# A change to a kernel

A Trainium2 kernel in raw Bass. Each change is traced through the code before it is run; then its result is given, and at the end why.

## The inputs

From the reference program:

~~~python
D_MODEL = 1024
BATCH = 1
SEQ = 256
DEPTH = 2
N_A_LAYERS = DEPTH // 2
N_B_LAYERS = DEPTH - N_A_LAYERS
D_FF = ((8 * D_MODEL // 3) + 127) // 128 * 128
CONV_WIDTH = 31
HEAD_DIM = 128
N_HEADS = D_MODEL // HEAD_DIM
MOBA_BLOCK = 256
MOBA_TOPK = 3
Q_CHUNK = 32
RMS_EPS = 1e-6
LN_EPS = 1e-5
MACARON_WEIGHT = 0.5
NEG_INF = -1e30
GRID_W = 64
NORM_EPS = 1e-6
NA_HEADS = 8
NA_HEAD_DIM = 64
NA_WIDTH = NA_HEADS * NA_HEAD_DIM
NA_KH_MAX = 8
NA_KW = 16
SSD_D_INNER = D_MODEL
SSD_HEAD_DIM = 64
SSD_HEADS = SSD_D_INNER // SSD_HEAD_DIM
SSD_GROUPS = 4
SSD_STATE = 128
SSD_CONV = 4
SSD_CHUNK = 128
SSD_CONV_DIM = SSD_D_INNER + 2 * SSD_GROUPS * SSD_STATE
DT_MIN = 0.001
DT_MAX = 0.1
EVEN_SPLITS = [NA_WIDTH, 2 * NA_WIDTH, 3 * NA_WIDTH,
               3 * NA_WIDTH + SSD_D_INNER,
               3 * NA_WIDTH + SSD_D_INNER + SSD_CONV_DIM]
EVEN_IN_WIDTH = 3 * NA_WIDTH + SSD_D_INNER + SSD_CONV_DIM + 2 * SSD_HEADS
EVEN_MIX_WIDTH = NA_WIDTH + SSD_D_INNER
def setup_inputs(seed=0):
    out = dict(first_inputs(seed))
    for name, value in second_inputs(seed + 1).items():
        if name != "x":
            out[name + "_2"] = value
    return out
def setup_inputs(seed=0):
    import zlib
    import numpy as np
    out = dict(_drawn_inputs(seed))
    spreads = {}
    factors = {'ffn_norm_post': 3.133,
     'kv_norm': 3.862,
     'even_mix_norm_2': 4.556,
     'na_q_norm_2': 8.0,
     'na_k_norm_2': 8.0,
     'na_rel_bias_2': 8.0,
     'ssd_conv_b_2': 8.0,
     'ssd_D_2': 200.0,
     'ssd_out_norm_2': 6.736,
     'odd_mix_norm_2': 8.0,
     'gqa_q_norm_2': 8.0,
     'gqa_k_norm_2': 8.0,
     'ffn_norm_2': 5.234}
    for name, (base, spread) in spreads.items():
        noise = np.random.default_rng([zlib.crc32(name.encode()), seed]).standard_normal(out[name].shape)
        drawn = base * np.exp(spread * noise) if base else spread * noise
        out[name] = __import__('jax').numpy.asarray(drawn.astype(out[name].dtype))
    for name, factor in factors.items():
        out[name] = (out[name] * factor).astype(out[name].dtype)
    return out
~~~

## The kernel

This version passes the check below. Parts that the changes do not touch are left out, as marked.

~~~python
from contextlib import ExitStack
import numpy as np
import concourse.bass as bass
from concourse import mybir
F32 = mybir.dt.float32
F32R = mybir.dt.float32r
ACT = mybir.ActivationFunctionType
ALU = mybir.AluOpType
AX = mybir.AxisListType
D = 1024
FF = 2816
NJ = FF // 256
# ... lines 13 to 148 left out
STAGES = ("a", "conv", "b", "c", "attn", "d", "even", "e", "odd", "f")
# ... lines 150 to 152 left out
ENTRY = {"a": "pre00", "conv": "mixpre0", "b": "pre01", "c": "pre10", "attn": "kv", "d": "pre11", "even": "evenmix",
         "e": "ffn0", "odd": "oddmix", "f": "ffn1"}
AFTER = {s: ENTRY[q] for s, q in zip(STAGES, STAGES[1:])}
# ... lines 156 to 182 left out
        self.engine, self.seen = engine, {}
    def wait_ge(self, steps, *step):
        if isinstance(self.engine, Silent):
            return
        n = steps.at[step]
        if self.seen.get(steps, 0) < n:
            self.engine.wait_ge(steps.sem, n)
            self.seen[steps] = n
# ... lines 191 to 195 left out
def build(nc, x_in, w_in, rows_in, small_in, cols_in, bias_in, taps_in, rpb_in, cst_in, out):
    ctx = ExitStack()
    with ctx:
# ... lines 199 to 204 left out
        ps = ctx.enter_context(nc.psum_tensor("ps", [128, 4096], F32))
        def bank(b, n=1):
            return ps[:, 512 * b:512 * (b + n)]
# ... lines 208 to 212 left out
        xTh = sb("xTh", [128, 8, 2, 128], F32R)
        xTl = sb("xTl", [128, 8, 2, 128], F32R)
# ... lines 215 to 221 left out
        mhalf = sb("mhalf", [128, 8])
        ones2 = sb("ones2", [2, 128], F32R)
        stats = {}
        def stat(name, n=1):
            if name not in stats:
                stats[name] = (sum(k for _, k in stats.values()), n)
            a, n = stats[name]
            assert a + n <= 512
            return st[:, a:a + n]
# ... lines 231 to 317 left out
        with ExitStack() as ph:
            od = Room()
            od.qg = sb("qg", [128, 2, D], F32, ph)
# ... lines 321 to 323 left out
            od.vg = sb("vg", [128, 2, 256], F32, ph)
            od.kg = sb("kg", [128, 2, 256], F32, ph)
# ... lines 326 to 334 left out
        multiplied = steps("multiplied")
        projected, tail = steps("projected"), steps("tail")
        flipped, turned = steps("flipped"), steps("turned")
        formed = steps("formed")
        scored, valued = steps("scored"), steps("valued")
        squared, act_hi, silu, hT_hi = steps("squared"), steps("act_hi"), steps("silu"), steps("hT_hi")
        kept, exped, copied = steps("kept"), steps("exped"), steps("copied")
        act_lo, hT_lo, scaled, added, product = steps("act_lo"), steps("hT_lo"), steps("scaled"), steps("added"), steps("product")
        peaked, weighed, convolved, roped, made = steps("peaked"), steps("weighed"), steps("convolved"), steps("roped"), steps("made")
        mean, rstd, pooled = steps("mean"), steps("rstd"), steps("pooled")
# ... lines 345 to 351 left out
        def split_of(p):
            return (lo_pool, p) if (p,) in lo_pool.at else (lo, p)
        def hi_part(p, k):
            return wh[:, p % RING, :].rearrange("p (k n) -> p k n", k=k)
        def lo_part(p, k):
            return wl[:, p % RAW, :].rearrange("p (k n) -> p k n", k=k)
        def halves(b, n=4):
            return bank(b).rearrange("p (k n) -> p k n", k=n)
        GROUPS = (2, 3, 0, 1)
        def M_of(u, r):
            return ev.xc[:, 4 * (u % 2) + 2 * r:4 * (u % 2) + 2 * r + 2, :].rearrange("p c (u n) -> p (c u) n", u=2)
# ... lines 363 to 369 stand in the diff
        def hood_P(i):
            a = (8, 12, 4)[i % 3]
            return ev.xc[:, a:a + 4, :].rearrange("p (t h) n -> p t h n", t=2)
        def hood_PT(i):
# ... lines 374 to 382 left out
        def used(p):
            return (multiplied, p) if (p,) in multiplied.at else (multiplied, p + 1)
# ... lines 385 to 398 left out
            def fill(self, most, done):
                while most and self.room(done):
                    self.need(self.next + 1)
                    most -= 1
            def need(self, upto):
                while self.next < upto:
                    self.split(self.next)
                    self.next += 1
        def tensor_program(pe, on):
            emptied = {}
            def clear(*banks):
                for b in banks:
                    for s in emptied.pop(b, ()):
                        on.wait_ge(*s)
            def mm(o, lhs, rhs, start, stop):
                return pe.matmul(o, lhs, rhs, start=start, stop=stop, skip_group_check=False)
            def mm3(o, lh, ll, rh, rl, start, stop):
                mm(o, lh, rh, start, False)
                mm(o, lh, rl, False, False)
                return mm(o, ll, rh, False, stop)
# ... lines 419 to 422 left out
            def project(name, p, t, b, emptied_by, act=(xTh, xTl), bias=None, mid=None):
                on.wait_ge(act_lo, name, t, 1)
# ... lines 425 to 428 left out
                for half in range(2):
                    on.wait_ge(*split_of(p + half))
                    H, L = hi_part(p + half, 4), lo_part(p + half, 4)
# ... lines 432 to 435 left out
                    if t == 1:
                        m.then_inc(*multiplied(p + half))
                    elif half == 1:
                        m.then_inc(*projected(p))
                    if half == 0 and mid:
                        mid()
            def project_t(name, p, act, b0, emptied_by, mid=None):
                on.wait_ge(act_lo, name, 0, 1)
                on.wait_ge(act_lo, name, 1, 1)
                on.wait_ge(*split_of(p))
                on.wait_ge(*split_of(p + 1))
                for n in range(4):
# ... lines 448 to 452 left out
                    for kk in range(8):
                        H, L = hi_part(p + kk // 4, 4), lo_part(p + kk // 4, 4)
# ... lines 455 to 464 left out
            def down(stage, p, t, lhs, first, last, emptied_by, mid=None):
# ... lines 466 to 468 left out
                H, L = hi_part(p, 2), lo_part(p, 2)
# ... lines 470 to 482 left out
            def turn_in(name, t):
                on.wait_ge(ident_in)
                on.wait_ge(scaled, name, t)
                for b in range(2):
                    clear(6 + b)
                    transposes(6 + b, [xn[:, t, 512 * b + 128 * k:512 * b + 128 * k + 128] for k in range(4)]).then_inc(*flipped(name, t, b))
                    emptied[6 + b] = [(act_lo, name, t, b)]
            def post_step(stage, t):
                return (product, "post", stage, t) if stage in POST else (added, stage, t)
# ... lines 492 to 543 left out
            def conv():
# ... lines 545 to 603 left out
                for t in range(2):
                    for q in range(4):
# ... lines 606 to 613 left out
                        H, L = hi_part(p, 2), lo_part(p, 2)
# ... lines 615 to 701 left out
            def even():
# ... lines 703 to 778 left out
                def turn_ssd(l):
                    on.wait_ge(made, "ssd_out", l)
                    b0 = 2 if l else 6
                    for b in range(2):
                        clear(b0 + b)
                        transposes(b0 + b, [xn[:, l, 512 * b + 128 * k:512 * b + 128 * k + 128] for k in range(4)]).then_inc(*flipped("ssd", l, b))
                        emptied[b0 + b] = [(act_lo, "ssd", l, b)]
                def scores(i):
# ... lines 787 to 794 left out
                    m.then_inc(*scored("hood", i))
                    emptied[6] = emptied[7] = [(weighed, "hood", i, 1)]
                def turn(i, kk):
# ... lines 798 to 804 left out
                    m.then_inc(*turned("hood", i, kk))
                    emptied[b] = [(copied, "hood", i, kk)]
                def values(i):
# ... lines 808 to 813 left out
                    m.then_inc(*valued("hood", i))
                    emptied[5] = [(act_lo, "ohood", i)]
                def out_ssd(q, t, mid=None):
                    on.wait_ge(act_lo, "ssd", t, 1)
                    down("even", p0 + 18 + q, t, lambda k: (xTh[:, 2 * q + k, t, :], xTl[:, 2 * q + k, t, :]), q == 0, False, None, mid)
                def out_hood(q, t):
                    on.wait_ge(act_lo, "ohood", 2 * q + 1)
                    down("even", p0 + 22 + q, t, lambda k: (ev.oTh[:, 2 * q + k, t, :], ev.oTl[:, 2 * q + k, t, :]), False, q == 1, post_step("even", t))
# ... lines 822 to 827 left out
                on.wait_ge(act_lo, "evenmix", 1, 1)
# ... lines 829 to 865 left out
                crossing(1)
                qk_turn(1, 1, 6)
                decays(5)
                outputs(4)
# ... lines 870 to 904 stand in the diff
            def odd():
                p0 = FIRST["odd"]
# ... lines 907 to 914 stand in the diff
                    transposes(6 + t, [od.kd[:, t, k, :, :].rearrange("p a d -> p (a d)") for k in range(4)]).then_inc(*flipped("kg", t))
                    emptied[6 + t] = [(copied, "kTg", t)]
                def q_turn(j, t):
                    on.wait_ge(roped, "qg", j, t)
                    b = gqa_turn_bank(j, t)
# ... lines 920 to 1007 stand in the diff
            ffn("b")
            ffn("c")
            attn()
            ffn("d")
            even()
            ffn("e")
            odd()
            ffn("f")
        def xn_free(stage, t):
            return {"conv": (act_lo, "convout", t, 1), "attn": (flipped, "mixpre1", t, 1), "even": (flipped, "ssd", t, 1)}.get(
                stage, (flipped, ENTRY[stage], t, 1))
        def tmp_free(stage, t):
            before = [q for q in STAGES[:STAGES.index(stage)] if q in POST]
            if t:
                return (squared, AFTER[stage], 0) if AFTER[stage] in LATE else (added, stage, 0)
            return (squared, ENTRY[stage], 1) if ENTRY[stage] in LATE else (added, before[-1], 1)
        def summed(stage, t):
            return (multiplied, FIRST[stage] + PIECES[stage] - 1) if t else (tail, stage)
# ... lines 1026 to 1031 left out
        def scalar_program(act, on):
            def split(p):
# ... lines 1034 to 1036 left out
                act.activation(wh[:, p % RING, :], raw[:, p % RAW, :], ACT.Copy).then_inc(*hi(p))
            ring = Ring(split)
            def norm_stat(name, stage, t):
# ... lines 1040 to 1047 left out
                act.activation(tmp[:, :] if name in LATE else xn[:, t, :], x[:, t, :], ACT.Square, accum_out=stat(("pre", name, t))).then_inc(*squared(name, t))
            def post_stat(stage, t):
# ... lines 1050 to 1052 left out
                act.activation(tmp[:, :], bank(2 * t, 2), ACT.Square, accum_out=stat(("post", stage, t))).then_inc(*squared("post", stage, t))
            def turn_in(name, t, dst=xTh, free=None):
                for b in range(2):
                    on.wait_ge(flipped, name, t, b)
                    if free:
                        on.wait_ge(*free)
                    act.activation(dst[:, 4 * b:4 * b + 4, t, :], halves(6 + b), ACT.Copy).then_inc(*act_hi(name, t, b))
# ... lines 1060 to 1066 left out
            def tables(j):
                if j == 2:
                    on.wait_ge(const_in["dft"])
                    act.activation(cv.dfh[:, :], cv.df[:, :], ACT.Copy).then_inc(*copied("dft"))
                    on.wait_ge(taps_in_)
                    act.activation(cv.th[:, :], cv.taps[:, :], ACT.Copy).then_inc(*copied("taps"))
                i = j - 2
                if i < 8:
                    on.wait_ge(bias_in_[max(0, i // 2 - 1)])
                    act.activation(cv.bhl[:, 512 * i:512 * i + 512], bias_row_of(i), ACT.Copy).then_inc(*copied("bias", i))
                n = j - 4
                if 0 <= n < 4:
# ... lines 1079 to 1083 left out
                    act.activation(cv.W[:, 2 * part, u], src, ACT.Copy).then_inc(*copied("spectra", n))
            def ffn(f, free, beside=None):
                r, name, p0 = rooms[f], ENTRY[f], FIRST[f]
                def gate(j, t):
                    on.wait_ge(*filled(ffn_cols(f, j), t))
                    if j >= 2:
                        on.wait_ge(turned, f, j - 2, 0)
                    on.wait_ge(rstd, name, t)
                    act.activation(r.sg[:, j % 2, t, :], bank(ffn_bank(j, t))[:, 0:256], ACT.Silu, scale=stat(("r", name, t))).then_inc(*silu(f, j, t))
                def turn(j, ts):
                    b = turn_bank(j, ts[0])
                    on.wait_ge(turned, f, j, ts[0])
                    if j >= 2:
                        on.wait_ge(multiplied, ffn_rows(f, j - 2))
                    u = slice(ts[0], ts[-1] + 1)
                    src = bank(b).rearrange("p (f t n) -> p f t n", f=2, t=2)[:, :, u, :]
                    act.activation(r.hTh[:, j % 2, :, u, :], src, ACT.Copy).then_inc(*hT_hi(f, j, ts[0]))
# ... lines 1101 to 1237 left out
                def turn(i):
                    s = i % 2
                    for kk in range(2):
                        first = 128 if W[0] <= 128 * kk else 0
                        on.wait_ge(turned, tag, i, kk)
                        if i >= 2:
                            on.wait_ge(valued, tag, i - 2)
                        act.activation(r.PT[:, s, kk, :, first:256], halves(4 + kk, 2)[:, :, first:256], ACT.Copy).then_inc(*copied(tag, i, kk))
# ... lines 1246 to 1308 left out
            def even():
# ... lines 1310 to 1389 left out
                def group_squares(l):
                    ss = stat(("ssd", l), 4)
                    on.wait_ge(made, "ssd_gate", l)
                    for g in range(4):
                        a = act.activation(ev.zs[:, l, 256 * g:256 * g + 256], xn[:, l, 256 * g:256 * g + 256], ACT.Square, accum_out=ss[:, g:g + 1])
                    a.then_inc(*squared("ssd", l))
                def turn_ssd(l):
                    for b in range(2):
                        on.wait_ge(flipped, "ssd", l, b)
                        on.wait_ge(multiplied, p0 + 17)
                        act.activation(xTh[:, 4 * b:4 * b + 4, l, :], halves((2 if l else 6) + b), ACT.Copy).then_inc(*act_hi("ssd", l, b))
# ... lines 1401 to 1408 left out
                def turn(i, kk):
                    on.wait_ge(turned, "hood", i, kk)
                    if i >= 2:
                        on.wait_ge(valued, "hood", i - 2)
                    else:
                        on.wait_ge(weighed, "ssd", 7, 1)
                        on.wait_ge(formed, "off", 1)
                    act.activation(hood_PT(i)[:, kk, :, :], halves(hood_bank(i, kk), 2), ACT.Copy).then_inc(*copied("hood", i, kk))
                def values(i):
                    on.wait_ge(valued, "hood", i)
                    on.wait_ge(squared, "ssd", 1)
                    act.activation(ev.oTh[:, i, :, :], bank(5)[:, 0:256].rearrange("p (t n) -> p t n", t=2), ACT.Copy).then_inc(*act_hi("ohood", i))
                on.wait_ge(cols_in_)
                on.wait_ge(act_lo, "evenmix", 0, 1)
                act.activation(ev.wdh[:, :, :], wd, ACT.Copy).then_inc(*copied("wd"))
# ... lines 1424 to 1435 left out
                act.activation(ev.dtT[:, :], bank(2)[0:32, 0:256], ACT.Copy).then_inc(*copied("dtT"))
# ... lines 1437 to 1489 left out
                decays(3)
                qk_turn(1, 0, 7)
                ring.fill(1, p0 + 16)
                v_part(1)
# ... lines 1494 to 1530 stand in the diff
                ring.fill(1, p0 + 23)
                seam("even", 1, p0 + 24)
            def odd():
                p0 = FIRST["odd"]
                r = rooms["odd"]
                def kv_stat(t):
                    on.wait_ge(*filled(p0, t))
                    head_stat(od.kg[:, t, :].rearrange("p (h d) -> p h d", d=64), bank(2 * t)[:, 0:256], 4, "kg", t)
                def v_copy(t):
                    on.wait_ge(made, "kg", t)
                    act.activation(od.vg[:, t, :], bank(2 * t)[:, 256:512], ACT.Copy).then_inc(*copied("vg", t))
                def k_copy(t):
                    on.wait_ge(flipped, "kg", t)
                    act.activation(od.kTg[:, :, 128 * t:128 * t + 128], halves(6 + t), ACT.Copy).then_inc(*copied("kTg", t))
                def q_stat(j, t):
                    n = 2 * j + t
                    on.wait_ge(*filled(p0 + 2 + 2 * j, t))
                    if n:
                        on.wait_ge(peaked, "qg", (n - 1) // 2, (n - 1) % 2)
                    head_stat(od.sq[:, :].rearrange("p (h d) -> p h d", d=64), bank((1, 3, 0, 1)[n]), 8, "qg", j, t)
                def q_turn(j, t):
                    on.wait_ge(flipped, "qg", j, t)
                    act.activation(od.qTg[:, 4 * j:4 * j + 4, 128 * t:128 * t + 128], halves(gqa_turn_bank(j, t)), ACT.Copy).then_inc(*copied("qTg", j, t))
                def scores(i):
                    for hh in range(2):
                        a, rr = 12 * (i % 3) + 6 * hh, gqa_root(2 * i + hh)
                        on.wait_ge(peaked, "gqa", i, hh)
                        if i >= 3:
                            on.wait_ge(turned, "gqa", i - 3, 1)
                        for t in range(2):
# ... lines 1561 to 1628 stand in the diff
                seam("odd", 1, p0 + 10)
            norm_stat("pre00", None, 0)
            turn_in("pre00", 0)
            ring.fill(2, 0)
# ... lines 1633 to 1636 left out
            ffn("b", (multiplied, FIRST["conv"] + 11))
            ffn("c", input_free("b"))
            attn()
            ffn("d", (multiplied, FIRST["attn"] + 15))
            even()
            ffn("e", (multiplied, FIRST["even"] + 23))
            odd()
            ffn("f", (multiplied, FIRST["odd"] + 9))
        def vector_program(dve, on):
            TT, TS, STT = dve.tensor_tensor, dve.tensor_scalar, dve.scalar_tensor_tensor
            def split(p):
                on.wait_ge(hi, p)
                TT(wl[:, p % RAW, :], raw[:, p % RAW, :], wh[:, p % RING, :].bitcast(F32), ALU.subtract).then_inc(*lo(p))
            ring = Ring(split)
            def pre_scale(name, stage, t, of=None):
# ... lines 1652 to 1663 left out
                else:
                    STT(xn[:, t, :], x[:, t, :], stat(("r", of or name, t)), gain(name), ALU.mult, ALU.mult).then_inc(*scaled(name, t))
            def post_scale(stage, t):
# ... lines 1667 to 1676 left out
                STT(tmp[:, :], bank(2 * t, 2), stat(("r", "post", stage, t)), gain(POST[stage]), ALU.mult, ALU.mult).then_inc(*product("post", stage, t))
                on.wait_ge(product, "post", stage, t)
                TT(x[:, t, :], x[:, t, :], tmp[:, :], ALU.add).then_inc(*added(stage, t))
            def turn_in(name, t, dst=(xTh, xTl)):
                for b in range(2):
                    on.wait_ge(act_hi, name, t, b)
                    u = slice(4 * b, 4 * b + 4)
                    TT(dst[1][:, u, t, :], halves(6 + b), dst[0][:, u, t, :].bitcast(F32), ALU.subtract).then_inc(*act_lo(name, t, b))
# ... lines 1685 to 1693 left out
            def tables(j):
                if j == 2:
                    on.wait_ge(copied, "dft")
                    TT(cv.dfl[:, :], cv.df[:, :], cv.dfh[:, :].bitcast(F32), ALU.subtract).then_inc(*made("dft"))
                    on.wait_ge(copied, "taps")
                    TT(cv.tl[:, :], cv.taps[:, :], cv.th[:, :].bitcast(F32), ALU.subtract).then_inc(*made("taps"))
                i = j - 2
                if i < 8:
                    row, both = bias_row_of(i), cv.bhl[:, 512 * i:512 * i + 512]
                    on.wait_ge(copied, "bias", i)
                    TT(row, row, both.bitcast(F32), ALU.subtract).then_inc(*made("bias_lo", i))
# ... lines 1705 to 1713 left out
                def turn(j, ts):
                    u = slice(ts[0], ts[-1] + 1)
                    src = bank(turn_bank(j, ts[0])).rearrange("p (f t n) -> p f t n", f=2, t=2)[:, :, u, :]
                    on.wait_ge(hT_hi, f, j, ts[0])
                    TT(r.hTl[:, j % 2, :, u, :], src, r.hTh[:, j % 2, :, u, :].bitcast(F32), ALU.subtract).then_inc(*hT_lo(f, j, ts[0]))
# ... lines 1719 to 1859 left out
            def attention(tag, stage, n_pairs, M, W, oT, pool, bias, done, beside):
                r = rooms[stage]
                def scale(i):
# ... lines 1863 to 1947 left out
            def even():
# ... lines 1949 to 2048 left out
                def skipped(l):
# ... lines 2050 to 2073 left out
                def turn_ssd(l):
                    for b in range(2):
                        on.wait_ge(act_hi, "ssd", l, b)
                        u = slice(4 * b, 4 * b + 4)
                        TT(xTl[:, u, l, :], halves((2 if l else 6) + b), xTh[:, u, l, :].bitcast(F32), ALU.subtract).then_inc(*act_lo("ssd", l, b))
# ... lines 2079 to 2096 left out
                def divide(i):
                    P, a = hood_P(i), 12 * (i % 3)
                    for t in range(2):
                        n = a + 6 * t
                        on.wait_ge(exped, "hood", i, t)
# ... lines 2102 to 2106 left out
                def values(i):
                    on.wait_ge(act_hi, "ohood", i)
                    TT(ev.oTl[:, i, :, :], bank(5)[:, 0:256].rearrange("p (t n) -> p t n", t=2), ev.oTh[:, i, :, :].bitcast(F32), ALU.subtract).then_inc(*act_lo("ohood", i))
                on.wait_ge(copied, "wd")
                TT(ev.wdl[:, :, :], wd, ev.wdh[:, :, :].bitcast(F32), ALU.subtract).then_inc(*made("wd"))
# ... lines 2112 to 2164 left out
                qk_scale(1, 1)
                ring.fill(1, p0 + 15)
                steps_x(3)
                weigh(3)
                ring.fill(1, p0 + 16)
# ... lines 2170 to 2176 stand in the diff
                weigh(5)
# ... lines 2178 to 2199 stand in the diff
                divide(3)
# ... lines 2201 to 2208 stand in the diff
                ring.fill(1, p0 + 23)
                seam("even", 1, p0 + 24)
            def odd():
                p0 = FIRST["odd"]
                r = rooms["odd"]
                def tables_of_gains():
                    on.wait_ge(const_in["cs"])
                    on.wait_ge(small_in_)
                    on.wait_ge(act_lo, "oddmix", 0, 1)
                    for m, name in enumerate(("gq", "gk")):
                        g64 = small[:, SMALL[name][0]:SMALL[name][0] + 64]
                        turned64 = bass.AP(tensor=g64.tensor, offset=g64.offset + 1, ap=[list(g64.ap[0]), [0, 2], [2, 32], [-1, 2]])
                        TT(od.gcs[:, m, 0, :, :], od.cs[:, 0, :, :], spread(g64, 1, 2), ALU.mult)
                        v = TT(od.gcs[:, m, 1, :, :].rearrange("p t (m u) -> p t m u", u=2),
                               od.cs[:, 1, :, :].rearrange("p t (m u) -> p t m u", u=2), turned64, ALU.mult)
                    v.then_inc(*made("gcs"))
                before = []
                def rope(m, src, n, t, dst, *name):
# ... lines 2227 to 2229 left out
                    if before:
                        on.wait_ge(roped, *before[-1])
                    before.append(name)
                    TT(b.rearrange("p h (m u) -> p h m u", u=2), sw, spread(od.gcs[:, m, 1, t, :].rearrange("p (m u) -> p m u", u=2), 1, n), ALU.mult)
                    TT(a, src, spread(od.gcs[:, m, 0, t, :], 1, n), ALU.mult).then_inc(*made("rope", *name))
# ... lines 2235 to 2237 left out
                    v.then_inc(*roped(*name))
                def k_part(t):
                    dst = od.kg[:, t, :].rearrange("p (h d) -> p h d", d=64)
                    head_sum(dst, 4, "kg", t)
                def k_rope(t):
                    dst = od.kg[:, t, :].rearrange("p (h d) -> p h d", d=64)
                    head_scale(dst, bank(2 * t)[:, 0:256], 4, "kg", t)
                    on.wait_ge(made, "kg", t)
                    rope(1, dst, 4, t, [od.kd[:, t, :, 0, :], od.kd[:, t, :, 1, :]], "kg", t)
                def q_rope(j, t):
                    b = (1, 3, 0, 1)[2 * j + t]
# ... lines 2249 to 2259 stand in the diff
                        TT(r.sm[:, a:a + 2], r.sm[:, a:a + 2], gqa_root(2 * i + hh), ALU.mult).then_inc(*peaked("gqa", i, hh))
                def scale(i):
                    for hh in range(2):
                        a = 12 * (i % 3) + 6 * hh
                        on.wait_ge(exped, "gqa", i, hh)
                        dve.reciprocal(r.sm[:, a + 4:a + 6], r.sm[:, a + 2:a + 4]).then_inc(*made("rc", "gqa", i, hh))
                        on.wait_ge(made, "rc", "gqa", i, hh)
                        for t in range(2):
                            P = r.sc[:, i % 3, t, hh, :]
                            v = TS(P, P, r.sm[:, a + 4 + t:a + 5 + t], None, ALU.mult)
# ... lines 2270 to 2323 stand in the diff
                seam("odd", 1, p0 + 10)
            pre_scale("pre00", None, 0)
            turn_in("pre00", 0)
            ring.fill(2, 0)
            pre_scale("pre00", None, 1)
# ... lines 2329 to 2339 left out
            odd()
            ffn("f")
        def gpsimd_program(pool, on):
            def root(name, ss, mul, add, n=1, to=None):
# ... lines 2344 to 2346 left out
                on.wait_ge(pooled, "mhalf")
                pool.tensor_tensor(r, v, mhalf[:, 0:n], ALU.pow).then_inc(*rstd(*name))
# ... lines 2349 to 2366 left out
            def even():
                on.wait_ge(act_lo, "evenmix", 0, 1)
                pool.memset(ev.xp[:, :, 0:2], 0.0)
                pool.memset(ev.xp[:, :, 258:260], 0.0).then_inc(*pooled("xp"))
                def qk_root(j, t):
                    mul, add = (1.0 / 64, 1e-6) if j else (1.0, 64e-6)
                    on.wait_ge(peaked, "qk", j, t)
                    root(("qk", j, t), stat(("ss", "qk", j, t), 8), mul, add, 8)
                def group_root(l):
                    on.wait_ge(squared, "ssd", l)
                    root(("ssd", l), stat(("ssd", l), 4), 1.0 / 256, 1e-6, 4)
# ... lines 2378 to 2383 left out
                seam("even")
            def odd():
                def head_root(name, n):
                    on.wait_ge(peaked, *name)
                    mul, add = (1.0 / 64, 1e-6) if name[0] == "kg" else (1.0, 64e-6)
# ... lines 2389 to 2396 stand in the diff
                seam("odd")
            pool.memset(mhalf[:, :], -0.5).then_inc(*pooled("mhalf"))
            for t in range(2):
                pre_root("pre00", t)
# ... lines 2401 to 2408 left out
            odd()
        def sync_program(sp, on):
# ... lines 2411 to 2461 left out
            on.wait_ge(act_lo, "kv", 0, 1)
# ... lines 2463 to 2469 left out
            on.wait_ge(act_lo, "evenmix", 0, 1)
# ... lines 2471 to 2502 left out
        for program, engine in programs:
# ... lines 2504 to 2525 left out
~~~

## The check

Each version is built for the chip and then run in the instruction-level simulator with its race detector on. The run must end, and the outputs must be finite and agree with the reference within bounds. A version can fail by a data race, a semaphore race, a deadlock, NaN or inf, wrong values, a read of memory that it has not written, or a refusal by the build. The simulator fills memory that was never written with NaN and refuses most reads of bytes that still belong to an earlier tile.

## Change 1, to the kernel above

~~~diff
--- before.py
+++ after.py
@@ -363,7 +363,9 @@
         def xe_of(l):
             return ev.xc[:, 12 - 4 * l:16 - 4 * l, :].rearrange("p c n -> p (c n)")
         def gqa_turn_bank(j, t):
-            return 7 if j else 6 + t
+            return 2 + t if j else 6 + t
+        def gqa_bank(i, kk):
+            return 4 + kk if i == 7 else 6
         def gqa_root(h):
             a = 2 * (h % 8)
             return stat(("r", "qg", h // 8), 16)[:, a:a + 2]
@@ -870,35 +872,36 @@
                 decays(6)
                 outputs(5)
                 turn_ssd(0)
-                out_ssd(0, 0)
                 decays(7)
                 outputs(6)
-                out_ssd(1, 0)
+                out_ssd(0, 0)
                 scores(0)
                 outputs(7)
+                out_ssd(1, 0)
+                scores(1)
                 out_ssd(2, 0)
-                scores(1)
+                turn(0, 0)
+                scores(2)
+                turn(0, 1)
+                turn_ssd(1)
                 out_ssd(3, 0)
-                turn(0, 0)
-                turn(0, 1)
-                scores(2)
-                turn_ssd(1)
+                turn(1, 0)
                 values(0)
-                turn(1, 0)
+                turn(1, 1)
                 out_ssd(0, 1)
-                turn(1, 1)
                 scores(3)
+                turn(2, 0)
+                values(1)
+                turn(2, 1)
                 out_ssd(1, 1)
-                values(1)
-                turn(2, 0)
-                turn(2, 1)
                 out_hood(0, 0)
                 values(2)
                 turn(3, 0)
                 turn(3, 1)
                 out_ssd(2, 1)
                 values(3)
-                out_ssd(3, 1, lambda: out_hood(1, 0))
+                out_ssd(3, 1)
+                out_hood(1, 0)
                 out_hood(0, 1)
                 turn_in(AFTER["even"], 0)
                 out_hood(1, 1)
@@ -907,8 +910,8 @@
                 r = rooms["odd"]
                 def kv_part(t):
                     project("oddmix", p0, t, 2 * t, (copied, "vg", t))
-                def q_part(j, t, mid=None):
-                    project("oddmix", p0 + 2 + 2 * j, t, (1, 3, 0, 1)[2 * j + t], (roped, "qg", j, t), mid=mid)
+                def q_part(t, mid=None):
+                    project("oddmix", p0 + 2, t, 1 + 2 * t, (roped, "qg", 0, t), mid=mid)
                 def kv_turn(t):
                     on.wait_ge(roped, "kg", t)
                     clear(6 + t)
@@ -920,88 +923,119 @@
                     clear(b)
                     transposes(b, [od.qg[:, t, 512 * j + 128 * k:512 * j + 128 * k + 128] for k in range(4)]).then_inc(*flipped("qg", j, t))
                     emptied[b] = [(copied, "qTg", j, t)]
+                def q_quarter(t, n):
+                    p = p0 + 4 + n // 2
+                    on.wait_ge(*split_of(p))
+                    if n == 0:
+                        clear(t)
+                        emptied[t] = [(roped, "qg", 1, t)]
+                    H, L = hi_part(p, 4), lo_part(p, 4)
+                    for k in range(2 * (n % 2), 2 * (n % 2) + 2):
+                        kk = 4 * (n // 2) + k
+                        m = mm3(bank(t), xTh[:, kk, t, :], xTl[:, kk, t, :], H[:, k, :], L[:, k, :], kk == 0, kk == 7)
+                    if t and n % 2:
+                        m.then_inc(*multiplied(p))
+                    elif n == 3:
+                        m.then_inc(*projected(p0 + 4))
                 def scores(i):
                     on.wait_ge(copied, "kTg", 1)
                     on.wait_ge(copied, "qTg", i // 4, 1)
-                    for hh in range(2):
-                        clear(4 + hh)
-                        u = slice(64 * hh, 64 * hh + 64)
-                        for t in range(2):
+                    clear(4, 5)
+                    for t in range(2):
+                        for hh in range(2):
+                            u = slice(64 * hh, 64 * hh + 64)
                             m = mm(bank(4 + hh)[:, 256 * t:256 * t + 256], od.qTg[u, i, 128 * t:128 * t + 128], od.kTg[u, i // 2, :], True, True)
-                        m.then_inc(*scored("gqa", i, hh))
-                        emptied[4 + hh] = [(exped, "gqa", i, hh)]
+                    m.then_inc(*scored("gqa", i))
+                    emptied[4], emptied[5] = [(exped, "gqa", i, 0)], [(exped, "gqa", i, 1)]
                 def turn(i, kk):
                     on.wait_ge(made, "gqa", i)
-                    clear(6)
+                    b = gqa_bank(i, kk)
+                    clear(b)
                     for hh in range(2):
                         for t in range(2):
-                            m = pe.transpose(bank(6)[:, 256 * hh + 128 * t:256 * hh + 128 * t + 128],
+                            m = pe.transpose(bank(b)[:, 256 * hh + 128 * t:256 * hh + 128 * t + 128],
                                              r.sc[:, i % 3, t, hh, 128 * kk:128 * kk + 128], ident[:, :])
                     m.then_inc(*turned("gqa", i, kk))
-                    emptied[6] = [(copied, "gqa", i, kk)]
+                    emptied[b] = [(copied, "gqa", i, kk)]
                 def values(i):
-                    clear(7)
-                    for hh in range(2):
-                        for kk in range(2):
-                            on.wait_ge(copied, "gqa", i, kk)
-                            m = mm(bank(7)[64 * hh:64 * hh + 64, 0:256], od.vg[:, kk, 64 * (i // 2):64 * (i // 2) + 64],
+                    if i == 0:
+                        clear(7)
+                    elif i >= 2:
+                        on.wait_ge(act_lo, "ogqa", i - 2)
+                    for kk in range(2):
+                        on.wait_ge(copied, "gqa", i, kk)
+                        for hh in range(2):
+                            m = mm(bank(7)[64 * hh:64 * hh + 64, 256 * (i % 2):256 * (i % 2) + 256], od.vg[:, kk, 64 * (i // 2):64 * (i // 2) + 64],
                                    r.PT[:, i % 2, kk, hh, :], kk == 0, kk == 1)
                     m.then_inc(*valued("gqa", i))
                     emptied[7] = [(act_lo, "ogqa", i)]
-                def out(q, t, mid=None):
-                    on.wait_ge(act_lo, "ogqa", 2 * q + 1)
-                    down("odd", p0 + 6 + q, t, lambda k: (xTh[:, 2 * q + k, t, :], xTl[:, 2 * q + k, t, :]), q == 0, q == 3, post_step("odd", t), mid)
-                def keys():
-                    kv_turn(0)
-                    kv_turn(1)
-                    q_turn(0, 0)
+                def out(i, t, mid=None):
+                    p, k = p0 + 6 + i // 2, i % 2
+                    on.wait_ge(act_lo, "ogqa", i)
+                    on.wait_ge(*split_of(p))
+                    if i == 0:
+                        clear(2 * t, 2 * t + 1)
+                    H, L = hi_part(p, 2), lo_part(p, 2)
+                    for half in range(2):
+                        if half and mid:
+                            mid()
+                        u = slice(512 * half, 512 * half + 512)
+                        m = mm3(bank(2 * t + half), xTh[:, i, t, :], xTl[:, i, t, :], H[:, k, u], L[:, k, u], i == 0, i == 7)
+                    if t == 1 and k == 1:
+                        m.then_inc(*multiplied(p))
+                    elif i == 7:
+                        m.then_inc(*tail("odd"))
+                    if i == 7:
+                        emptied[2 * t] = emptied[2 * t + 1] = [post_step("odd", t)]
                 kv_part(0)
-                q_part(0, 0, lambda: turn_in("oddmix", 1))
+                q_part(0, lambda: turn_in("oddmix", 1))
                 kv_part(1)
-                q_part(0, 1)
-                q_part(1, 0, keys)
+                q_part(1)
+                q_quarter(0, 0)
+                q_quarter(0, 1)
+                kv_turn(0)
+                kv_turn(1)
+                q_turn(0, 0)
                 q_turn(0, 1)
-                q_part(1, 1, lambda: scores(0))
+                q_quarter(0, 2)
+                scores(0)
+                q_quarter(0, 3)
+                q_quarter(1, 0)
                 scores(1)
+                q_quarter(1, 1)
                 turn(0, 0)
-                q_turn(1, 0)
+                q_quarter(1, 2)
+                q_quarter(1, 3)
                 turn(0, 1)
                 scores(2)
+                q_turn(1, 0)
+                values(0)
                 turn(1, 0)
-                values(0)
                 turn(1, 1)
+                scores(3)
                 q_turn(1, 1)
-                scores(3)
+                values(1)
                 turn(2, 0)
-                values(1)
+                out(0, 0)
                 turn(2, 1)
-                scores(4)
-                out(0, 0)
-                turn(3, 0)
-                values(2)
-                turn(3, 1)
-                out(0, 1)
-                scores(5)
-                turn(4, 0)
-                values(3)
-                turn(4, 1)
-                out(1, 0)
-                scores(6)
-                turn(5, 0)
-                values(4)
-                turn(5, 1)
-                out(1, 1)
-                scores(7)
-                turn(6, 0)
-                values(5)
-                turn(6, 1)
-                out(2, 0)
+                for i in range(3, 7):
+                    scores(i + 1)
+                    out(i - 3, 1)
+                    values(i - 1)
+                    turn(i, 0)
+                    out(i - 2, 0)
+                    turn(i, 1)
+                out(4, 1)
+                values(6)
                 turn(7, 0)
-                values(6)
                 turn(7, 1)
-                out(2, 1, lambda: values(7))
-                out(3, 0)
-                out(3, 1, lambda: turn_in(AFTER["odd"], 0))
+                out(5, 0)
+                values(7)
+                out(6, 0)
+                out(7, 0)
+                out(5, 1)
+                out(6, 1)
+                out(7, 1, lambda: turn_in(AFTER["odd"], 0))
             turn_in("pre00", 0)
             ffn("a", spectrum)
             conv()
@@ -1494,37 +1528,37 @@
                 decays(4)
                 ring.fill(1, p0 + 17)
                 qk_turn(1, 1, 6)
+                group_squares(0)
                 decays(5)
-                group_squares(0)
                 decays(6)
-                ring.fill(1, p0 + 18)
                 turn_ssd(0)
                 decays(7)
+                ring.fill(1, p0 + 18)
                 ring.need(p0 + 22)
                 scores(0)
                 group_squares(1)
+                turn(0, 0)
                 scores(1)
-                turn(0, 0)
                 turn(0, 1)
+                turn_ssd(1)
                 scores(2)
-                turn_ssd(1)
                 turn(1, 0)
                 values(0)
                 turn(1, 1)
                 ring.fill(1, p0 + 19)
+                turn(2, 0)
+                values(1)
+                turn(2, 1)
                 scores(3)
-                values(1)
                 on.wait_ge(pooled, "mhalf")
                 act.activation(stat("table2"), mhalf[:, 0:1], ACT.Silu)
-                turn(2, 0)
-                turn(2, 1)
                 ring.fill(1, p0 + 20)
                 ring.need(p0 + 24)
                 values(2)
                 turn(3, 0)
                 turn(3, 1)
+                values(3)
                 ring.fill(1, p0 + 21)
-                values(3)
                 seam("even", 0, p0 + 21)
                 ring.fill(1, p0 + 22)
                 turn_in(AFTER["even"], 0, free=(multiplied, p0 + 21))
@@ -1561,68 +1595,61 @@
                             e = act.activation(r.sc[:, i % 3, t, hh, :], bank(4 + hh)[:, 256 * t:256 * t + 256], ACT.Exp,
                                                bias=r.sm[:, a + t:a + t + 1], scale=rr[:, t:t + 1], accum_out=r.sm[:, a + 2 + t:a + 3 + t])
                         e.then_inc(*exped("gqa", i, hh))
-                def turn(i):
-                    for kk in range(2):
-                        on.wait_ge(turned, "gqa", i, kk)
-                        if i >= 2:
-                            on.wait_ge(valued, "gqa", i - 2)
-                        act.activation(r.PT[:, i % 2, kk, :, :], halves(6, 2), ACT.Copy).then_inc(*copied("gqa", i, kk))
+                def turn(i, kk):
+                    on.wait_ge(turned, "gqa", i, kk)
+                    if i >= 2:
+                        on.wait_ge(valued, "gqa", i - 2)
+                    act.activation(r.PT[:, i % 2, kk, :, :], halves(gqa_bank(i, kk), 2), ACT.Copy).then_inc(*copied("gqa", i, kk))
                 def values(i):
                     on.wait_ge(valued, "gqa", i)
                     on.wait_ge(multiplied, p0 + 5)
-                    act.activation(xTh[:, i, :, :], bank(7)[:, 0:256].rearrange("p (t n) -> p t n", t=2), ACT.Copy).then_inc(*act_hi("ogqa", i))
+                    act.activation(xTh[:, i, :, :], bank(7)[:, 256 * (i % 2):256 * (i % 2) + 256].rearrange("p (t n) -> p t n", t=2), ACT.Copy).then_inc(*act_hi("ogqa", i))
                 ring.need(p0 + 2)
+                on.wait_ge(pooled, "mhalf")
+                act.activation(stat("table3"), mhalf[:, 0:1], ACT.Exp)
                 kv_stat(0)
-                ring.fill(1, p0)
                 ring.need(p0 + 4)
                 turn_in("oddmix", 1, free=input_free("e"))
                 q_stat(0, 0)
                 v_copy(0)
+                kv_stat(1)
                 ring.fill(1, p0)
-                kv_stat(1)
                 q_stat(0, 1)
-                ring.fill(1, p0 + 2)
                 v_copy(1)
                 ring.need(p0 + 6)
-                ring.fill(1, p0 + 2)
                 k_copy(0)
                 k_copy(1)
                 q_turn(0, 0)
+                q_turn(0, 1)
+                ring.fill(1, p0 + 2)
+                scores(0)
                 q_stat(1, 0)
-                q_turn(0, 1)
-                ring.fill(2, p0 + 4)
-                scores(0)
+                scores(1)
+                turn(0, 0)
                 q_stat(1, 1)
+                turn(0, 1)
+                scores(2)
                 q_turn(1, 0)
-                scores(1)
-                turn(0)
-                scores(2)
-                turn(1)
                 values(0)
+                turn(1, 0)
+                turn(1, 1)
+                scores(3)
                 q_turn(1, 1)
-                scores(3)
-                turn(2)
-                ring.fill(1, p0 + 6)
                 values(1)
-                ring.need(p0 + 10)
-                scores(4)
-                turn(3)
-                values(2)
-                ring.fill(1, p0 + 6)
-                scores(5)
-                turn(4)
-                ring.fill(1, p0 + 7)
-                values(3)
-                scores(6)
-                turn(5)
-                values(4)
-                scores(7)
+                turn(2, 0)
+                ring.fill(1, p0 + 3)
+                for i in range(3, 7):
+                    turn(i - 1, 1)
+                    scores(i + 1)
+                    values(i - 1)
+                    turn(i, 0)
+                    ring.fill(1, p0 + i + 1)
+                turn(6, 1)
+                values(6)
+                turn(7, 0)
+                turn(7, 1)
+                values(7)
                 ring.fill(1, p0 + 8)
-                turn(6)
-                values(5)
-                turn(7)
-                values(6)
-                values(7)
                 seam("odd", 0, p0 + 8)
                 ring.fill(1, p0 + 9)
                 turn_in(AFTER["odd"], 0, free=(tail, "odd"))
@@ -2170,7 +2197,6 @@
                 skipped(0)
                 steps_x(4)
                 weigh(4)
-                ring.fill(1, p0 + 17)
                 gated(0)
                 crossed(1)
                 steps_x(5)
@@ -2178,22 +2204,23 @@
                 normed(0)
                 steps_x(6)
                 weigh(6)
-                ring.fill(1, p0 + 18)
+                ring.fill(1, p0 + 17)
                 turn_ssd(0)
                 steps_x(7)
                 weigh(7)
+                skipped(1)
+                ring.fill(1, p0 + 18)
                 ring.need(p0 + 22)
                 scores(0)
-                skipped(1)
                 gated(1)
-                scores(1)
                 divide(0)
                 normed(1)
+                scores(1)
                 divide(1)
                 scores(2)
                 turn_ssd(1)
+                divide(2)
                 values(0)
-                divide(2)
                 ring.fill(1, p0 + 19)
                 scores(3)
                 values(1)
@@ -2201,8 +2228,8 @@
                 ring.fill(1, p0 + 20)
                 ring.need(p0 + 24)
                 values(2)
+                values(3)
                 ring.fill(1, p0 + 21)
-                values(3)
                 seam("even", 0, p0 + 21)
                 ring.fill(1, p0 + 22)
                 turn_in(AFTER["even"], 0)
@@ -2249,11 +2276,12 @@
                     on.wait_ge(squared, "qg", j, t)
                     rope(0, bank(b).rearrange("p (h d) -> p h d", d=64), 8, t,
                          [od.qg[:, t, 512 * j:512 * j + 512].rearrange("p (h d) -> p h d", d=64)], "qg", j, t)
+                def q_sum(j, t):
                     head_sum(od.sq[:, :].rearrange("p (h d) -> p h d", d=64), 8, "qg", j, t)
                 def scores(i):
+                    on.wait_ge(scored, "gqa", i)
                     for hh in range(2):
                         a = 12 * (i % 3) + 6 * hh
-                        on.wait_ge(scored, "gqa", i, hh)
                         dve.tensor_reduce(r.sm[:, a:a + 2], bank(4 + hh).rearrange("p (t n) -> p t n", t=2), AX.X, ALU.max, negate=True).then_inc(*made("peak", i, hh))
                         on.wait_ge(rstd, "qg", i // 4, 1)
                         on.wait_ge(made, "peak", i, hh)
@@ -2270,54 +2298,45 @@
                     v.then_inc(*made("gqa", i))
                 def values(i):
                     on.wait_ge(act_hi, "ogqa", i)
-                    TT(xTl[:, i, :, :], bank(7)[:, 0:256].rearrange("p (t n) -> p t n", t=2), xTh[:, i, :, :].bitcast(F32), ALU.subtract).then_inc(*act_lo("ogqa", i))
+                    TT(xTl[:, i, :, :], bank(7)[:, 256 * (i % 2):256 * (i % 2) + 256].rearrange("p (t n) -> p t n", t=2), xTh[:, i, :, :].bitcast(F32), ALU.subtract).then_inc(*act_lo("ogqa", i))
                 ring.need(p0 + 2)
-                ring.fill(1, p0)
                 turn_in("oddmix", 1)
                 tables_of_gains()
                 k_part(0)
                 ring.need(p0 + 4)
                 k_rope(0)
                 q_rope(0, 0)
+                k_part(1)
+                q_sum(0, 0)
                 ring.fill(1, p0)
-                k_part(1)
+                k_rope(1)
                 q_rope(0, 1)
-                k_rope(1)
+                q_sum(0, 1)
+                ring.need(p0 + 6)
+                scores(0)
                 ring.fill(1, p0 + 2)
-                ring.need(p0 + 6)
-                ring.fill(1, p0 + 2)
+                scale(0)
+                scores(1)
                 q_rope(1, 0)
-                ring.fill(2, p0 + 4)
-                scores(0)
+                q_sum(1, 0)
+                scale(1)
+                scores(2)
                 q_rope(1, 1)
-                scores(1)
-                scale(0)
-                scores(2)
-                scale(1)
                 values(0)
+                q_sum(1, 1)
+                scale(2)
                 scores(3)
-                scale(2)
-                ring.fill(1, p0 + 6)
+                ring.fill(1, p0 + 3)
                 values(1)
-                ring.need(p0 + 10)
-                scores(4)
-                scale(3)
-                values(2)
-                ring.fill(1, p0 + 6)
-                scores(5)
-                scale(4)
-                ring.fill(1, p0 + 7)
-                values(3)
-                scores(6)
-                scale(5)
-                values(4)
-                scores(7)
-                scale(6)
-                ring.fill(1, p0 + 8)
-                values(5)
+                for i in range(3, 7):
+                    scale(i)
+                    scores(i + 1)
+                    ring.fill(1, p0 + i + 1)
+                    values(i - 1)
                 scale(7)
                 values(6)
                 values(7)
+                ring.fill(1, p0 + 8)
                 seam("odd", 0, p0 + 8)
                 ring.fill(1, p0 + 9)
                 turn_in(AFTER["odd"], 0)
@@ -2389,8 +2408,8 @@
                     to = None if name[0] == "kg" else stat(("r", "qg", name[1]), 16).rearrange("p (h t) -> p t h", t=2)[:, name[2], :]
                     root(name, stat(("ss", *name), n), mul, add, n, to)
                 head_root(("kg", 0), 4)
+                head_root(("kg", 1), 4)
                 head_root(("qg", 0, 0), 8)
-                head_root(("kg", 1), 4)
                 head_root(("qg", 0, 1), 8)
                 head_root(("qg", 1, 0), 8)
                 head_root(("qg", 1, 1), 8)
~~~

### Trace

1. Hunks in order.
 - `gqa_turn_bank`: q turns for j=1 go to banks 2 and 3. New `gqa_bank`: bank 6, or 4+kk for i=7.
 - PE `even`: `out_ssd`, `scores`, `turn`, `turn_ssd`, `values` reordered (banks 0-7, P/PT slots).
 - PE `odd`: `q_part` only for j=0. `q_quarter` for pieces p0+4, p0+5 into bank t. `scores` signals once per i. `values` uses half of bank 7 by i%2. `out` per head pair i. New call order.
 - ACT `even` and `odd`: reordered; `turn(i, kk)`; `values` reads the half of bank 7; `table3` activation; some `ring.fill` lines gone.
 - DVE `even` and `odd`: reordered; `q_sum` split from `q_rope`; `values` reads the half of bank 7; some `ring.fill` lines gone.
 - Pool: `("kg", 1)` before `("qg", 0, 0)`.

2. `even`, PE against ACT and DVE. ACT runs `scores(0)`, `group_squares(1)`, `turn(0, 0)`, `scores(1)`, `turn(0, 1)`. DVE runs `scores(0)`, `gated(1)`, `divide(0)`, `normed(1)`, `scores(1)`. `divide(0)` waits `exped` 0, issued on ACT before `group_squares(1)`; the gate precedes `divide(0)`. PE `scores(2)` clears on `weighed` hood 1, from DVE `scores(1)`, and `turn(0, 1)` follows it. No cycle among the visible waits. The last trip: PE `turn(2,0)`, `values(1)`, `turn(2,1)` matches ACT's order exactly, and DVE `divide(2)` comes before `values(0)`, needing only ACT `scores(2)`, which is earlier. Multiplied order p0+18, 19, 20, 21, 22, 23 is kept.

3. `q_quarter`. t=0, n=0 clears bank 0 on `(copied, "vg", 0)`; `v_copy` waits `made kg 0`, so DVE's read is over too. Contraction index kk = 4*(n//2)+k runs 0..7, with start at 0 and stop at 7. Signals: t=0, n=3 gives `projected(p0 + 4)`; t=1 gives `multiplied` p0+4 at n=1 and p0+5 at n=3. These are the names `project` gave. For t=1, `clear(1)` waits `roped qg 0 0`. `q_stat`/`q_rope` read banks 0 and 1 for j=1: the right banks.

4. q squares. `od.sq` is overwritten by `q_stat(0, 1)` only after `peaked qg 0 0`, which `q_sum(0, 0)` supplies. DVE does `k_part(1)` first, which needs ACT `kv_stat(1)`, issued before `q_stat(0, 1)`. Pool's new order kg0, kg1, qg00 matches. Closed.

5. Removed DVE `ring.fill(1, p0)` ahead of `turn_in("oddmix", 1)`. Could the split of p0+2 now come too late? PE `q_part(0)` waits `split_of(p0+2)` in half 0, before its mid `turn_in`. DVE now reaches `ring.need(p0 + 4)` only after `turn_in("oddmix", 1)`, which waits on ACT, which waits on that PE transpose. That is a cycle if the ring's `next` is exactly p0+2 there. The end of `ffn("e")` and its seam are left out; they may already have advanced `next` or split p0+2. This stays possible, not shown.

6. Later ring. After `ring.need(p0 + 6)`, the out pieces p0+6..p0+9 come from fills at p0+2, p0+3, p0+4, p0+5, each before the matching `out` (p0+6 before `out(0,0)`, p0+7 before `out(2,0)`, p0+9 before `out(6,0)`), provided each has room. `room` is not printed; no contradiction follows.

7. `scores` and `turn` in `odd`. `scores` clears banks 4 and 5 on both `exped` steps, writes both, and signals on the last matmul; matmuls complete in order by the Trainium skill's tensor engine page. Bank 4 holds partitions from row group 0-1 and bank 5 from 2-3, so different row tiles use different banks. `turn(7, kk)` clears 4 and 5 on `exped` 7, and ACT reads the same banks. Sound.

8. `out`. t=0 uses banks 0 and 1, cleared on `roped qg 1 *`; t=1 uses banks 2 and 3, cleared on `copied qTg 1 *`. Start at i=0, stop at i=7. `multiplied(p)` fires at t=1 with odd i, in order p0+6..p0+9, and `tail` at i=7, t=0. xTh is overwritten only after `multiplied p0+5`. Closed.

9. `values` with bank 7 in halves. Data overlap: values(i) reuses a half after `act_lo ogqa i-2`; that closes by address. Start flags: `kk == 0` clears the written bits of the bank on the 64 partitions of hh, which are two whole quadrants. The other half is finished and keeps its data, and hh=0 and hh=1 lie in different quadrants, so the interleaving adds up correctly.

10. Does the bank itself stay exclusive? The Trainium skill's PSUM page says a TensorE write and a VectorE or ScalarE access to one bank and quadrant collide even at disjoint columns, with no stall. The unconditional `clear(7)`, which waited `act_lo ogqa i-1`, is gone.
 - i=1: PE `values(1)` takes neither branch and waits only `copied gqa 1 0/1`. ACT's `values(0)` precedes `turn(1, 0)` and `turn(1, 1)` on its strict FIFO, so ACT's read is ordered.
 - DVE's `values(0)` reads bank 7 columns 0:256. It stands after `q_rope(1, 1)`. PE's waits before `values(1)`: `made gqa 1` (DVE `scale(1)`, earlier), `exped` 2 for `scores(3)` (ACT, earlier), `roped qg 1 1` for `q_turn(1, 1)` (DVE, just before the read). None covers the DVE subtract.
 - Middle trip, i=4 of the loop: PE `values(3)` waits `act_lo 1` and `copied gqa 3`. DVE `values(2)` stands at the end of its i=3 trip, after `scale(3)` and `scores(4)`. PE had `made gqa 3` from `scale(3)`, and `out(1, *)` asks only `act_lo 1`. So `act_lo 2` is not ordered with the matmul into columns 256:512.
 - Last: `values(7)` waits `act_lo 5`; `out(5, 0)` just before it also asks only 5. `act_lo 6` is unawaited.
 Thus a PE write and a DVE read share bank 7 on all partitions with nothing ordering them.

11. Does this kernel otherwise respect that rule? `v_copy` waits `made kg` though it reads columns 256:512 and DVE reads 0:256: that wait serves bank exclusion. `q_rope` waits `squared` before reading the bank ACT squared. The halved bank 7 breaks that discipline.

12. Weighing. The data dependences, flags and visible semaphores hold. The bank 7 overlap in `values` is unordered for the successive pairs examined; the ring cycle of step 5 hangs on unprinted lines. The forecast is an unordered PE write and DVE read of PSUM bank 7, reported as a race.

Verdict before the run: it fails with a data race (chance of passing: 27 in 100).

### Result

The version failed with a data race.

~~~text
PsumBankConflict: PSUM bank conflict (core 0): PE WRITE(ps) and the earlier DVE READ(ps) both use PSUM bank 7, partitions 0-31, and nothing orders them: the earlier instruction is DVE instruction #860 and engine PE is only synchronized with DVE instructions through #859.
Prior Instruction I-11876 : DVE TensorTensor wait:S[s_act_hi]>=73 out=[dt.float32r@xTl_set:[[2048, 128], [1, 256]]] in=[dt.float32@ps_set+3584:[[4096, 128], [1, 256]], dt.float32@xTh_set:[[2048, 128], [1, 256]]] op=AluOpType.subtract  update:S[s_act_lo]++1
Current Instruction I-7356 :  PE Matmult out=[dt.float32@ps_set+3840:[[4096, 64], [1, 256]]] in=[dt.float32@PTg_set+1024:[[2048, 128], [1, 256]], dt.float32@vg_set:[[512, 128], [1, 64]]] start_tensor_calc=True stop_tensor_calc=False tile_size=(128, 64) tile_position=(0, 0) 
~~~

## Trying a fix

Step 10 found it. The message's DVE #860 is `values(0)` reading `ps_set+3584`; the PE matmul at `ps_set+3840` is `values(1)`. The halving dropped the wait for `act_lo` `ogqa` `i - 1`. Every `values` must take it; `clear(7)` supplies it and keeps the halves.

~~~diff
--- before.py
+++ after.py
@@ -959,8 +959,5 @@
                     emptied[b] = [(copied, "gqa", i, kk)]
                 def values(i):
-                    if i == 0:
-                        clear(7)
-                    elif i >= 2:
-                        on.wait_ge(act_lo, "ogqa", i - 2)
+                    clear(7)
                     for kk in range(2):
                         on.wait_ge(copied, "gqa", i, kk)
~~~

`emptied[7]` holds the previous `act_lo`, so each `values(i)` follows both readers of bank 7. In the loop, `act_lo` `ogqa` `i - 2` comes from the preceding DVE trip, whose ACT fill needs only `turn(i - 1, 0)`, already issued by PE; `values(7)` needs `act_lo` 6, after `scale(7)`. No cycle appears. The risk is a later fault that this one hid, in the reordered tail or unprinted ring lines. Chance of passing: 85 in 100.

The patched version passed the check.

The run confirms that `clear(7)` removes the reported conflict with the rest of the change in place; it was not run on a chip. The patch cures the fault. It gives up overlap of `values(i)` with the reads of pair i-1. "Every `values`" is too wide: `values(0)` clears on `copied` `qTg` 0 1, which `q_turn(0, 1)` left in `emptied[7]`. "Preceding DVE trip" fails at i = 3, and "needs only" guesses at the unprinted split and `room`.

## Why change 1 failed

The deciding rule, from the Trainium skill's PSUM page, is exclusion by bank and quadrant, even at disjoint columns. Before the change, the unconditional `clear(7)` with `emptied[7] = [(act_lo, "ogqa", i)]` kept it for pairs 2 to 7. For pair 1 it was `q_turn(1, 1)`, then also in bank 7, whose `clear(7)` took `act_lo` 0 ahead of `values(1)`. The change moved that turn to bank 3 and made the wait in `values` conditional, so nothing took it.

On a chip, harm follows whenever the two accesses overlap: the page reports `PSUM_COLLISION`, status 1004 and wrong data.

The trace in hindsight. Step 10 decided it: the i = 1 pair it traced is the reported one, and `roped qg 1 1` is the last DVE step PE awaits before the read. Its later pairs, `values(3)` and `values(7)`, also recount correctly, but no run reports them. Its sentence that the old `clear(7)` waited for `act_lo` of i-1 is false for `values(0)` and `values(1)`: at i = 1 that `clear(7)` waited for `copied` `qTg` 1 1.

Step 5 rested on left-out lines; its possible cycle is settled, since the patched version keeps that order and passed, and the failing run got past it. Step 6 rested on the unprinted `room`: which fill splits which piece was a guess, though the pass shows no hang. The divide lines in step 2 are also partly unprinted; the patched version leaves that part alone. Step 2 also calls the trip of pair 2 the last, but pair 3 follows it.

To carry over. When a change lets matmuls write one half of a PSUM bank while another engine may still read the other half in the same 32-partition quadrants, check that each write waits for the last reader of any columns of that bank in those quadrants, here `act_lo` of i-1 and not i-2.
